# A change to a kernel

A Trainium2 kernel in Tile for eight cores. Each change is traced through the code before it is run; then its result is given, and at the end why.

## The inputs

From the reference program:

~~~python
D_MODEL = 2048
BATCH = 1
SEQ = 512
DEPTH = 1
CHUNK = 64
D_MIX = D_MODEL
SB_HEADS = 8
SB_HEAD_DIM = 128
D_SB = SB_HEADS * SB_HEAD_DIM
POOL_WINDOWS = (2, 4, 8, 16)
POOL_GROUPS = len(POOL_WINDOWS)
D_POOL = D_MIX - D_SB
POOL_GROUP = D_POOL // POOL_GROUPS
D_IN = 4 * D_SB + 2 * D_POOL
Q_BLOCK = 128
EPS = 1e-6
kernel_name = "hybrid_stickbreak_pool_block"
_drawn_inputs = setup_float32
def setup_float32(seed: int = 0) -> dict:
    key = jax.random.key(0)
    ks = jax.random.split(key, 8)
    x = jax.random.normal(ks[0], (BATCH, SEQ, D_MODEL), jnp.float32)
    pre_norm_gain = 1.0 + 0.05 * jax.random.normal(ks[1], (DEPTH, D_MODEL), jnp.float32)
    w_in = jax.random.normal(ks[2], (DEPTH, D_MODEL, D_IN), jnp.float32) * D_MODEL ** -0.5
    w_pool = jax.random.normal(ks[3], (DEPTH, POOL_GROUPS, POOL_GROUP, POOL_GROUP), jnp.float32) * POOL_GROUP ** -0.5
    pool_scale = 1.0 + 0.1 * jax.random.normal(ks[4], (DEPTH, D_POOL), jnp.float32)
    w_out = jax.random.normal(ks[5], (DEPTH, D_MIX, D_MODEL), jnp.float32) * D_MIX ** -0.5
    post_norm_gain = 1.0 + 0.05 * jax.random.normal(ks[6], (DEPTH, D_MODEL), jnp.float32)
    return {"x": x, "pre_norm_gain": pre_norm_gain, "w_in": w_in, "w_pool": w_pool,
            "pool_scale": pool_scale, "w_out": w_out, "post_norm_gain": post_norm_gain}
def setup_float32(seed=0):
    import zlib
    import numpy as np
    out = dict(_drawn_inputs(seed))
    spreads = {}
    factors = {}
    for name, (base, spread) in spreads.items():
        noise = np.random.default_rng([zlib.crc32(name.encode()), seed]).standard_normal(out[name].shape)
        drawn = base * np.exp(spread * noise) if base else spread * noise
        out[name] = __import__('jax').numpy.asarray(drawn.astype(out[name].dtype))
    for name, factor in factors.items():
        out[name] = (out[name] * factor).astype(out[name].dtype)
    return out
def setup_inputs():
    return {k: jnp.asarray(v).astype(jnp.bfloat16) for k, v in setup_float32(0).items()}
~~~

## The kernel

This version passes the check below.

~~~python
import numpy as np
import concourse.bass as bass
from concourse import mybir
from concourse.libnrt import PhysicalAddress, get_dma_mask_from_physical, logical_to_physical_core_id
BF = mybir.dt.bfloat16
F32 = mybir.dt.float32
ALU = mybir.AluOpType
ET = mybir.EngineType
ACT = mybir.ActivationFunctionType
S = 512
D = 2048
KT = 16
EPS = 1e-6
HALO = 16
def input_shard_spec():
    return {
        "x": (None, "hbm", None),
        "w_pool": (None, ("core_a", "core_b"), None, None),
        "pool_scale": (None, ("core_a", "core_b")),
        "w_out": (None, None, ("core_a", "core_b", "hbm")),
        "post_norm_gain": (None, ("core_a", "core_b", "hbm")),
    }
def _inv_count_table():
    tab = np.zeros((8, 257), np.float32)
    for c in range(8):
        w = 2 << (c // 2)
        t = np.arange(256) + 256 * (c % 2)
        tab[c, :256] = 1.0 / np.minimum(t + 1, w)
        tab[c, 256] = c % 2
    return tab
def _gather_plan():
    plan, arrivals = [], []
    for node in range(4):
        phys = [logical_to_physical_core_id(lg, node, trn_type="TRN2") for lg in range(128)]
        sends, counts = {}, {}
        for lg in range(128):
            src, dst = phys[lg], phys[lg - lg % 8]
            mask = get_dma_mask_from_physical(src, dst)
            mate = phys[lg ^ 1]
            back = get_dma_mask_from_physical(mate, src)
            sends[src] = (lg % 8, (dst, mask), (mate, get_dma_mask_from_physical(src, mate), bin(back).count("1")))
            if lg % 8:
                counts[dst, lg % 8 == 7] = counts.get((dst, lg % 8 == 7), 0) + bin(mask).count("1")
        plan.append(sends)
        arrivals.append(counts)
    return plan, arrivals
def kernel(tc, ins, outs):
    nc = tc.nc
    x, w_in, w_pool, w_out = ins["x"], ins["w_in"], ins["w_pool"], ins["w_out"]
    pre_gain, post_gain, pool_scale = ins["pre_norm_gain"], ins["post_norm_gain"], ins["pool_scale"]
    out = outs[0]
    pid = nc.partition_id()
    plan, arrivals = _gather_plan()
    inv_tab = nc.inline_tensor(_inv_count_table(), name="inv_count")
    with (
        tc.sbuf_pool(name="const", bufs=1) as cp,
        tc.sbuf_pool(name="work", bufs=1) as wp,
        tc.psum_pool(name="psum", bufs=6) as pp,
        tc.psum_pool(name="psum2", bufs=1) as pp2,
        tc.manual_schedule(engines={ET.PE, ET.Activation, ET.DVE, ET.Pool, ET.SP}),
    ):
        def ps(name, shape=(128, 512), dt=F32):
            return pp.tile(list(shape), dt, name=name, tag="ps")
        gain_r = cp.tile([16, 128], BF, name="gain_r")
        xt = cp.tile([128, 2, D], BF, name="xt")
        def load_x(t, h):
            nc.sync.dma_start(out=xt[:, t, h * 1024:(h + 1) * 1024], in_=x[0, t * 128:(t + 1) * 128, h * 1024:(h + 1) * 1024])
        load_x(0, 0)
        nc.scalar.dma_start(out=gain_r[:], in_=pre_gain[0].rearrange("(k p) -> k p", p=128))
        load_x(1, 0)
        load_x(0, 1)
        load_x(1, 1)
        def w_tile(name):
            return cp.tile([128, KT, 256], BF, name=name)
        def load_w(wt, col, pieces, ks=None):
            for a, b in ks or [(i * 4, i * 4 + 4) for i in pieces]:
                nc.sync.dma_start(out=wt[:, a:b, :],
                                  in_=w_in[0, a * 128:b * 128, bass.ds((pid // 2) * 256 + col, 256)].rearrange("(k p) c -> p k c", p=128))
        wk, wq, wv, wga, wu, wgb, wo = [w_tile(n) for n in ("wk", "wq", "wv", "wga", "wu", "wgb", "wo")]
        k_pieces = [(0, 2), (2, 4), (4, 8), (8, 12), (12, 14), (14, 16)]
        load_w(wk, 1024, None, k_pieces)
        load_w(wq, 0, range(4))
        load_w(wv, 2048, range(4))
        load_w(wga, 3072, range(2))
        warm = cp.tile([128, 512], BF, name="warm")
        nc.vector.memset(warm[:], 0.0)
        ones_b = cp.tile([128, 128], BF, name="ones_b")
        nc.gpsimd.memset(ones_b[:], 1.0)
        ident = cp.tile([128, 128], BF, name="ident")
        nc.gpsimd.affine_select(ident[:], ones_b[:], pattern=[[-1, 128]], compare_op=ALU.is_equal, fill=0.0, base=0, channel_multiplier=1)
        nones = cp.tile([128, 128], BF, name="nones")
        nc.gpsimd.memset(nones[:], -1.0)
        ntri = cp.tile([128, 128], BF, name="ntri")
        nc.gpsimd.affine_select(ntri[:], nones[:], pattern=[[-1, 128]], compare_op=ALU.is_gt, fill=0.0, base=0, channel_multiplier=1)
        epst = cp.tile([128, 1], F32, name="epst")
        nc.vector.memset(epst[:], EPS)
        ident_f = cp.tile([128, 128], F32, name="ident_f")
        nc.vector.tensor_copy(ident_f[:], ident[:])
        ones_f = cp.tile([128, 1], F32, name="ones_f")
        nc.vector.memset(ones_f[:], 1.0)
        mhalf = cp.tile([128, 2], F32, name="mhalf")
        nc.vector.memset(mhalf[:], -0.5)
        warm_ps = ps("warm_ps")
        def warm_up(n, c=512):
            for _ in range(n):
                nc.tensor.matmul(warm_ps[:, 0:c], warm[:, 0:128], warm[:, 0:c], start=True, stop=True)
        act_junk = cp.tile([128, 1], F32, name="act_junk")
        nc.scalar.activation(act_junk[:], epst[:], ACT.Square)
        pidv = nc.vector.partition_id()
        own, mate_v = pidv % 2, pidv * 0 + 1 - pidv % 2
        lag0 = 14 - (pidv // 2) * 2 - (pidv // 4) * 2 - (pidv // 6) * 6
        xT = cp.tile([128, KT, 256], BF, name="xT")
        er = cp.tile([128, 2, HALO], F32, name="er")
        xrB = cp.tile([128, 2, 256], BF, name="xrB")
        ssq = cp.tile([128, 2], F32, name="ssq")
        ms = cp.tile([128, 2], F32, name="ms")
        rs = cp.tile([128, 2], F32, name="rs")
        sq_junk = wp.tile([128, D], BF, name="sq_junk")
        rsb_t = cp.tile([128, 256], F32, name="rsb")
        rsb = rsb_t[:]
        gain_b0 = cp.tile([128, 8, 128], BF, name="gain_b0")
        gain_b1 = cp.tile([128, 8, 128], BF, name="gain_b1")
        def x_T(t, h):
            tp = ps("tp", (128, 8, 128), BF)
            for kk in range(8):
                k = h * 8 + kk
                nc.tensor.transpose(tp[:, kk, :], xt[:, t, k * 128:(k + 1) * 128], ident[:])
            return tp
        def x_evac(tp, t, h):
            nc.vector.tensor_tensor(xT[:, h * 8:(h + 1) * 8, t * 128:(t + 1) * 128],
                                    tp[:], (gain_b1 if h else gain_b0)[:], op=ALU.mult)
        def square(t):
            nc.scalar.activation(sq_junk[:], xt[:, t, :], ACT.Square, scale=float(D) ** -0.5, accum_out=ssq[:, t:t + 1])
        warm_up(5)
        gain_ps = ps("gain_ps", (128, 16), BF)
        nc.tensor.transpose(gain_ps[:], gain_r[:], ident[0:16, 0:16])
        gain = cp.tile([128, 16], BF, name="gain")
        nc.vector.tensor_copy(gain[:], gain_ps[:])
        nc.vector.tensor_copy(gain_b0[:], gain[:, 0:8].unsqueeze(2).to_broadcast([128, 8, 128]))
        nc.scalar.copy(gain_b1[:], gain[:, 8:16].unsqueeze(2).to_broadcast([128, 8, 128]))
        for h in range(2):
            for t in range(2):
                x_evac(x_T(t, h), t, h)
        square(0)
        square(1)
        def acc(dst_ps, lhs, rhs, k0=0, k1=KT):
            for k in range(k0, k1):
                nc.tensor.matmul(dst_ps, lhs(k), rhs(k), start=(k == 0), stop=(k == KT - 1))
        def xs(k, c0=0, c1=256):
            return xT[:, k, c0:c1]
        def wcol(w, h):
            return lambda k: w[:, k, h * 128:(h + 1) * 128]
        kq = cp.tile([128, 2, 2, 256], BF, name="kq")
        v = cp.tile([128, 4, 128], BF, name="v")
        sga = cp.tile([128, 2, 256], BF, name="sga")
        kq_snd = cp.tile([128, 2, 256], BF, name="kq_snd")
        v_snd = cp.tile([128, 2, 128], BF, name="v_snd")
        ga_snd = cp.tile([128, 256], BF, name="ga_snd")
        all_a = cp.tile([128, 2, 8, 256], BF, name="all_a")
        all_b0 = cp.tile([128, 8, 256], BF, name="all_b0")
        all_b1 = cp.tile([128, 2, 8, 128], BF, name="all_b1")
        ssq_o = cp.tile([128, 4], F32, name="ssq_o")
        all_q = cp.tile([128, 4, 8], F32, name="all_q")
        all_o = cp.tile([128, 4, 8, 256], BF, name="all_o")
        with tc.collective(
            replica_groups=[list(range(8))],
            shared_outs=[all_a[:], all_b0[:], all_b1[:], all_q[:], all_o[:], kq[:], v[:], sga[:], er[:], xrB[:]],
            sems=21,
        ) as cc:
            sems = cc.sems
            def swap(items):
                for arm in tc.SwitchCoreId([ET.Pool]):
                    rank, _, (mate, mask, back) = plan[arm.node_id_4][int(arm) % 128]
                    pa = PhysicalAddress.from_phys(mate)
                    for sem, dst, src, whole in items(rank):
                        cc.remote_dma(dst, src, remote_sem=sem, pid=pa.pnc, routing_id=pa.rid, dma_engine_mask=mask)
                    counts = {}
                    for sem, dst, src, whole in items(rank):
                        n, _, w = counts.get(id(sem), (0, sem, []))
                        counts[id(sem)] = (n + back, sem, w + [whole])
                    for n, sem, w in counts.values():
                        cc.wait_inc(sem, n, acquire=w)
            k_ps = pp2.tile([128, 2, 512], F32, name="k_ps", tag="ps2")
            for a, b in k_pieces:
                for h in range(2):
                    acc(k_ps[:, h, 0:256], wcol(wk, h), xs, a, b)
            nc.vector.tensor_scalar(ms[:], ssq[:], EPS, None, op0=ALU.add)
            nc.gpsimd.tensor_tensor(rs[:], ms[:], mhalf[:], op=ALU.pow)
            scale = 1.0 / float(np.sqrt(128.0))
            q_ps = ps("q_ps", (128, 2, 256))
            acc(q_ps[:, 0, :], wcol(wq, 0), xs, 0, 10)
            rp = ps("rp", (128, 2, 128))
            for t in range(2):
                hi = wp.tile([128, 128], BF, name="dg_hi", bufs=2)
                nc.vector.tensor_scalar(hi[:], ident_f[:], rs[:, t:t + 1], None, op0=ALU.mult)
                lo = wp.tile([128, 128], BF, name="dg_lo", bufs=2)
                nc.vector.scalar_tensor_tensor(lo[:], ident_f[:], rs[:, t:t + 1], hi[:], op0=ALU.mult, op1=ALU.subtract)
                for p, d in enumerate((hi, lo)):
                    nc.tensor.matmul(rp[:, t, :], ones_b[:], d[:], start=(p == 0), stop=(p == 1))
            nc.scalar.copy(rsb, rp[:].rearrange("p t c -> p (t c)"))
            acc(q_ps[:, 0, :], wcol(wq, 0), xs, 10, 16)
            acc(q_ps[:, 1, :], wcol(wq, 1), xs)
            nc.vector.tensor_tensor(kq_snd[:, 0:1, :], k_ps[:, bass.ds(mate_v, 1), 0:256], rsb.unsqueeze(1), op=ALU.mult)
            nc.vector.tensor_tensor(kq[:, bass.ds(own, 1), 0, :], k_ps[:, bass.ds(own, 1), 0:256], rsb.unsqueeze(1), op=ALU.mult)
            nc.vector.scalar_tensor_tensor(kq_snd[:, 1:2, :], q_ps[:, bass.ds(mate_v, 1), :], scale, rsb.unsqueeze(1), op0=ALU.mult, op1=ALU.mult)
            nc.vector.scalar_tensor_tensor(kq[:, bass.ds(own, 1), 1, :], q_ps[:, bass.ds(own, 1), :], scale, rsb.unsqueeze(1), op0=ALU.mult, op1=ALU.mult)
            swap(lambda rank: [
                (sems[11], kq[:, rank % 2, :, :], kq_snd[:], kq[:]),
            ])
            nc.gpsimd.memset(wga[:, 8, 0:1], 0.0)
            load_w(wga, 3072, range(2, 4))
            load_w(wu, 4096, range(2))
            for t in range(2):
                v_ps = ps("v_ps%d" % t, (128, 2, 128))
                acc(v_ps[:].rearrange("p h c -> p (h c)"), lambda k: xs(k, t * 128, t * 128 + 128), lambda k: wv[:, k, :])
                nc.vector.tensor_scalar(v_snd[:, t, :].unsqueeze(1), v_ps[:, bass.ds(mate_v, 1), :], rs[:, t:t + 1], None, op0=ALU.mult)
                nc.vector.tensor_scalar(v[:, bass.ds(own * 2 + t, 1), :], v_ps[:, bass.ds(own, 1), :], rs[:, t:t + 1], None, op0=ALU.mult)
            swap(lambda rank: [
                (sems[14], v[:, rank % 2 * 2:rank % 2 * 2 + 2, :], v_snd[:], v[:]),
                (sems[14], xrB[:, 0, :], xt[:, 0, (rank ^ 1) * 256:(rank ^ 1) * 256 + 256], xrB[:]),
                (sems[14], xrB[:, 1, :], xt[:, 1, (rank ^ 1) * 256:(rank ^ 1) * 256 + 256], xrB[:]),
            ])
            nc.gpsimd.memset(wu[:, 8, 0:1], 0.0)
            load_w(wu, 4096, range(2, 4))
            load_w(wgb, 5120, range(4))
            wpl = cp.tile([128, 2, 256], BF, name="wpl")
            nc.sync.dma_start(out=wpl[:], in_=w_pool[0, 0].rearrange("(i p) d -> p i d", p=128))
            psc_b = cp.tile([128, 2], BF, name="psc_b")
            nc.sync.dma_start(out=psc_b[:], in_=pool_scale[0].rearrange("(i p) -> p i", p=128))
            invc = cp.tile([128, 257], F32, name="invc")
            nc.sync.dma_start(out=invc[:], in_=inv_tab[bass.ds(pid, 1), :].to_broadcast([128, 257]))
            ga_ps = ps("ga_ps", (128, 2, 256))
            acc(ga_ps[:, 0, :], wcol(wga, 0), xs, 0, 4)
            sp, ls = [None] * 4, [None] * 4
            def diagonal(blk):
                nc.gpsimd.affine_select(blk, blk, pattern=[[1, 128]], compare_op=ALU.is_gt, fill=0.0, base=0, channel_multiplier=-1)
            for j in (3, 2, 1, 0):
                n = S - 128 * j
                zj = ps("z%d" % j)
                kj = kq[:, j // 2, 0, j % 2 * 128:j % 2 * 128 + 128]
                for h in range(j // 2, 2):
                    q0 = max(0, j * 128 - h * 256)
                    z0 = h * 256 + q0 - j * 128
                    nc.tensor.matmul(zj[:, z0:z0 + 256 - q0], kj, kq[:, h, 1, q0:256], start=True, stop=True)
                sp[j] = wp.tile([128, n], BF, name="sp%d" % j)
                nc.scalar.activation(sp[j][:], zj[:, 0:n], ACT.Softplus)
                diagonal(sp[j][:, 0:128])
                ls[j] = wp.tile([128, n], F32, name="ls%d" % j)
                nc.scalar.activation(ls[j][:], zj[:, 0:n], ACT.Softplus, scale=-1.0)
            ga_own = wp.tile([128, 256], F32, name="ga_own")
            ga_mate = wp.tile([128, 256], F32, name="ga_mate")
            th_own = wp.tile([128, 256], F32, name="th_own")
            th_mate = wp.tile([128, 256], F32, name="th_mate")
            acc(ga_ps[:, 0, :], wcol(wga, 0), xs, 4, 16)
            acc(ga_ps[:, 1, :], wcol(wga, 1), xs)
            later = [None, wp.tile([128, 384], BF, name="later1"), wp.tile([128, 256], BF, name="later2"), sp[3]]
            nc.vector.tensor_copy(later[2][:, 0:128], sp[2][:, 0:128])
            nc.vector.tensor_tensor(later[2][:, 128:], sp[2][:, 128:], sp[3][:], op=ALU.add)
            nc.vector.tensor_copy(later[1][:, 0:128], sp[1][:, 0:128])
            nc.vector.tensor_tensor(later[1][:, 128:], sp[1][:, 128:], later[2][:], op=ALU.add)
            nc.vector.scalar_tensor_tensor(ga_mate[:].unsqueeze(1), ga_ps[:, bass.ds(mate_v, 1), :], 0.5, rsb.unsqueeze(1), op0=ALU.mult, op1=ALU.mult)
            nc.scalar.activation(th_mate[:], ga_mate[:], ACT.Tanh)
            aw = [None] * 4
            for j in (3, 2, 1, 0):
                n = S - 128 * j
                lw = ps("lw%d" % j)
                nc.tensor.matmul(lw[:, 0:n], ntri[:], sp[j][:], start=True, stop=(j == 3))
                if j < 3:
                    nc.tensor.matmul(lw[:, 128:n], nones[:], later[j + 1][:], start=False, stop=True)
                lws = wp.tile([128, n], F32, name="lws%d" % j)
                nc.vector.tensor_tensor(lws[:], lw[:, 0:n], ls[j][:], op=ALU.subtract)
                aw[j] = wp.tile([128, n], BF, name="a%d" % j)
                nc.scalar.activation(aw[j][:], lws[:], ACT.Exp)
                diagonal(aw[j][:, 0:128])
                if j == 2:
                    nc.vector.scalar_tensor_tensor(ga_snd[:], th_mate[:], 1.0, ga_mate[:], op0=ALU.add, op1=ALU.mult)
                    swap(lambda rank: [(sems[15], sga[:, rank % 2, :], ga_snd[:], sga[:])])
                    nc.gpsimd.memset(wo[:, 0, 0:1], 0.0)
                    for h in (0, 1):
                        nc.sync.dma_start(out=wo[:, h * 8:(h + 1) * 8, :], in_=w_out[0, h * 1024:(h + 1) * 1024, :].rearrange("(k p) c -> p k c", p=128))
                    pgain = cp.tile([128, 256], BF, name="pgain")
                    nc.sync.dma_start(out=pgain[:], in_=post_gain[0:1, :].to_broadcast([128, 256]))
            nc.vector.scalar_tensor_tensor(ga_own[:].unsqueeze(1), ga_ps[:, bass.ds(own, 1), :], 0.5, rsb.unsqueeze(1), op0=ALU.mult, op1=ALU.mult)
            nc.scalar.activation(th_own[:], ga_own[:], ACT.Tanh)
            uT = wp.tile([128, 2, 256], F32, name="uT")
            cs = wp.tile([128, 2, HALO + 256], F32, name="cs")
            es = wp.tile([128, 2, HALO], F32, name="es")
            mix_p = wp.tile([128, 2, 256], BF, name="mix_p")
            mtmp = wp.tile([128, 2, 256], F32, name="mtmp")
            u_ps = [ps("u_ps%d" % i, (128, 256)) for i in range(2)]
            def u_eval(i):
                nc.vector.tensor_tensor(uT[:, i, :], u_ps[i][:], rsb, op=ALU.mult)
            def u_scan(i):
                nc.vector.tensor_tensor_scan(cs[:, i, HALO:], ones_f[:].to_broadcast([128, 256]), uT[:, i, :], 0.0, op0=ALU.mult, op1=ALU.add)
            def window(i):
                nc.vector.tensor_tensor(mtmp[:, i, HALO:], cs[:, i, 2 * HALO:], cs[:, i, bass.ds(lag0 + HALO, 256 - HALO)], op=ALU.subtract)
                nc.vector.scalar_tensor_tensor(mix_p[:, i, HALO:], mtmp[:, i, HALO:], invc[:, 255:256], uT[:, i, HALO:], op0=ALU.mult, op1=ALU.subtract)
            acc(u_ps[0][:], wcol(wu, 0), xs)
            u_eval(0)
            nc.vector.scalar_tensor_tensor(sga[:, bass.ds(own, 1), :], th_own[:].unsqueeze(1), 1.0, ga_own[:].unsqueeze(1), op0=ALU.add, op1=ALU.mult)
            u_scan(0)
            window(0)
            acc(u_ps[1][:], wcol(wu, 1), xs)
            u_eval(1)
            u_scan(1)
            nc.vector.tensor_tensor(es[:], cs[:, :, 256:], cs[:, :, HALO + 255:].to_broadcast([128, 2, HALO]), op=ALU.subtract)
            swap(lambda rank: [(sems[20], er[:], es[:], er[:])])
            mix_a = cp.tile([128, 2, 256], BF, name="mix_a")
            y_ps = [ps("y_ps%d" % h, (128, 256)) for h in range(2)]
            for h in range(2):
                for j in range(2 * h + 2):
                    a0 = max(0, h * 256 - j * 128)
                    n = (h + 1) * 256 - j * 128 - a0
                    nc.tensor.matmul(y_ps[h][:, 256 - n:], v[:, j, :], aw[j][:, a0:a0 + n], start=(j == 0), stop=(j == 2 * h + 1))
            for h in range(2):
                nc.vector.tensor_tensor(mix_a[:, h, :], y_ps[h][:], sga[:, h, :], op=ALU.mult)
                cc.remote_dma_broadcast_einops(all_a[:, h, :, :], mix_a[:, h, :], remote_sem=sems[h], repeat="R p f -> S p R f")
                cc.wait_inc(sems[h], 16, acquire=[all_a[:, h, :, :]])
            window(1)
            psc = cp.tile([128, 2], F32, name="psc")
            nc.vector.tensor_copy(psc[:], psc_b[:])
            thb = wp.tile([128, 2, 256], F32, name="thb")
            gyb = wp.tile([128, 2, 256], F32, name="gyb")
            gb = wp.tile([128, 2, 256], F32, name="gb")
            mix_b = cp.tile([128, 2, 256], BF, name="mix_b")
            gb_ps = [ps("gb_ps%d" % i, (128, 256)) for i in range(2)]
            yb_ps = [ps("yb_ps%d" % i, (128, 256)) for i in range(2)]
            def gate_b(i, c0, c1):
                nc.vector.scalar_tensor_tensor(gb[:, i, c0:c1], gb_ps[i][:, c0:c1], 0.5, rsb[:, c0:c1], op0=ALU.mult, op1=ALU.mult)
                nc.scalar.activation(thb[:, i, c0:c1], gb[:, i, c0:c1], ACT.Tanh)
            def scaled_b(i, c0, c1):
                nc.vector.scalar_tensor_tensor(gyb[:, i, c0:c1], yb_ps[i][:, c0:c1], psc[:, i:i + 1], gb[:, i, c0:c1], op0=ALU.mult, op1=ALU.mult)
            def gated_b(i, c0, c1):
                nc.vector.scalar_tensor_tensor(mix_b[:, i, c0:c1], thb[:, i, c0:c1], 1.0, gyb[:, i, c0:c1], op0=ALU.add, op1=ALU.mult)
            acc(gb_ps[0][:], wcol(wgb, 0), xs)
            gate_b(0, 0, 256)
            nc.vector.tensor_scalar(cs[:, :, 0:HALO], er[:], invc[:, 256:257], None, op0=ALU.mult)
            nc.vector.tensor_tensor(mtmp[:, :, 0:HALO], cs[:, :, HALO:2 * HALO], cs[:, :, bass.ds(lag0, HALO)], op=ALU.subtract)
            nc.vector.tensor_tensor(mtmp[:, :, 0:HALO], mtmp[:, :, 0:HALO], invc[:, 0:HALO].unsqueeze(1).to_broadcast([128, 2, HALO]), op=ALU.mult)
            nc.vector.tensor_tensor(mix_p[:, :, 0:HALO], mtmp[:, :, 0:HALO], uT[:, :, 0:HALO], op=ALU.subtract)
            nc.vector.scalar_tensor_tensor(gyb[:, 0, :], thb[:, 0, :], 1.0, gb[:, 0, :], op0=ALU.add, op1=ALU.mult)
            acc(gb_ps[1][:], wcol(wgb, 1), xs, 0, 12)
            for i in range(2):
                for c in range(2):
                    nc.tensor.matmul(yb_ps[i][:], wpl[:, c, i * 128:(i + 1) * 128], mix_p[:, c, :], start=(c == 0), stop=(c == 1))
            nc.vector.scalar_tensor_tensor(mix_b[:, 0, :], yb_ps[0][:], psc[:, 0:1], gyb[:, 0, :], op0=ALU.mult, op1=ALU.mult)
            cc.remote_dma_broadcast_einops(all_b0[:], mix_b[:, 0, :], remote_sem=sems[2], repeat="R p f -> S p R f")
            cc.wait_inc(sems[2], 16, acquire=[all_b0[:]])
            acc(gb_ps[1][:], wcol(wgb, 1), xs, 12, 16)
            gate_b(1, 0, 128)
            gate_b(1, 128, 256)
            nc.scalar.activation(act_junk[:], epst[:], ACT.Sqrt)
            for t in range(2):
                scaled_b(1, t * 128, t * 128 + 128)
                gated_b(1, t * 128, t * 128 + 128)
                cc.remote_dma_broadcast_einops(all_b1[:, t], mix_b[:, 1, t * 128:t * 128 + 128], remote_sem=sems[12 + t], repeat="R p f -> S p R f")
                cc.wait_inc(sems[12 + t], 16, acquire=[all_b1[:, t]])
            o_ps = [ps("o_ps%d" % t, (128, 256)) for t in range(4)]
            def out_a(t):
                for r in range(8):
                    nc.tensor.matmul(o_ps[t][:], all_a[:, t // 2, r, (t % 2) * 128:(t % 2) * 128 + 128], wo[:, r, :], start=(r == 0), stop=False)
            def out_b(t, i):
                for g in range(4):
                    r = 2 * g + t // 2
                    lhsT = all_b1[:, t % 2, r, :] if i else all_b0[:, r, t % 2 * 128:t % 2 * 128 + 128]
                    nc.tensor.matmul(o_ps[t][:], lhsT, wo[:, 8 + 2 * g + i, :], start=False, stop=(i == 1 and g == 3))
            out_a(0)
            out_a(2)
            out_b(0, 0)
            out_b(2, 0)
            out_b(0, 1)
            out_b(2, 1)
            for t in (1, 3):
                out_a(t)
                out_b(t, 0)
                out_b(t, 1)
            o_junk = wp.tile([128, 256], BF, name="o_junk")
            og = [wp.tile([128, 256], F32, name="og%d" % t) for t in range(4)]
            sm = wp.tile([128, 4], F32, name="sm")
            sd = wp.tile([128, 4], F32, name="sd")
            rso = wp.tile([128, 4], F32, name="rso")
            for arm in tc.SwitchCoreId([ET.Pool, ET.SP, ET.Activation, ET.DVE]):
                rank, (dst, mask), _ = plan[arm.node_id_4][int(arm) % 128]
                pa = PhysicalAddress.from_phys(dst)
                def square(t):
                    nc.scalar.activation(o_junk[:], o_ps[t][:], ACT.Square, scale=float(D) ** -0.5, accum_out=ssq_o[:, t:t + 1])
                    cc.remote_dma_broadcast_einops(all_q[:, t, :], ssq_o[:, t:t + 1], remote_sem=sems[3 + t], repeat="R p f -> S p (R f)")
                    cc.wait_inc(sems[3 + t], 16, acquire=[all_q[:, t, :]])
                def gained(t):
                    nc.vector.tensor_tensor(og[t][:], o_ps[t][:], pgain[:], op=ALU.mult)
                def root(t):
                    nc.vector.reduce_sum(sm[:, t:t + 1], all_q[:, t, :], axis=mybir.AxisListType.X)
                    nc.scalar.activation(sd[:, t:t + 1], sm[:, t:t + 1], ACT.Sqrt, bias=epst[:])
                def normed(t):
                    xr = xt[:, t % 2, rank * 256:(rank + 1) * 256] if t // 2 == rank % 2 else xrB[:, t % 2, :]
                    nc.vector.reciprocal(rso[:, t:t + 1], sd[:, t:t + 1])
                    nc.vector.scalar_tensor_tensor(all_o[:, t, 0, :], og[t][:], rso[:, t:t + 1], xr, op0=ALU.mult, op1=ALU.add)
                def send(t, pieces):
                    if rank:
                        cc.remote_dma(all_o[:, t, rank, :], all_o[:, t, 0, :], remote_sem=sems[(16 if rank == 7 else 7) + t],
                                      pid=pa.pnc, routing_id=pa.rid, dma_engine_mask=mask)
                        return
                    for last, cuts in ((False, pieces), (True, (7, 8))):
                        cc.wait_inc(sems[(16 if last else 7) + t], arrivals[arm.node_id_4][dst, last], acquire=[all_o[:, t, cuts[0]:cuts[-1], :]])
                        for c, d in zip(cuts, cuts[1:]):
                            nc.sync.dma_start(out=out[0, t * 128:(t + 1) * 128, c * 256:d * 256], in_=all_o[:, t, c:d, :].rearrange("p r f -> p (r f)"))
                square(0)
                gained(0)
                square(2)
                gained(2)
                root(0)
                root(2)
                normed(0)
                send(0, (0, 2, 3, 7))
                normed(2)
                square(1)
                gained(1)
                send(2, (0, 7))
                root(1)
                square(3)
                normed(1)
                send(1, (0, 7))
                gained(3)
                root(3)
                normed(3)
                send(3, (0, 7))
~~~

## The check

Each version is built for the chip and then run in the instruction-level simulator with its race detector on. The run must end, and the outputs must be finite and agree with the reference within bounds. A version can fail by a data race, a semaphore race, a deadlock, NaN or inf, wrong values, a read of memory that it has not written, or a refusal by the build. The simulator fills memory that was never written with NaN and refuses most reads of bytes that still belong to an earlier tile. Tile gives a tile its slot at its first write; tiles of one tag take their slots in the order in which the code first writes them, while other ready work may be reordered; a deadlock over slots is found when the kernel is built.

## Change 1, to the kernel above

~~~diff
--- before.py
+++ after.py
@@ -165,7 +165,7 @@
         with tc.collective(
             replica_groups=[list(range(8))],
             shared_outs=[all_a[:], all_b0[:], all_b1[:], all_q[:], all_o[:], kq[:], v[:], sga[:], er[:], xrB[:]],
-            sems=21,
+            sems=15,
         ) as cc:
             sems = cc.sems
             def swap(items):
@@ -216,9 +216,9 @@
                 nc.vector.tensor_scalar(v_snd[:, t, :].unsqueeze(1), v_ps[:, bass.ds(mate_v, 1), :], rs[:, t:t + 1], None, op0=ALU.mult)
                 nc.vector.tensor_scalar(v[:, bass.ds(own * 2 + t, 1), :], v_ps[:, bass.ds(own, 1), :], rs[:, t:t + 1], None, op0=ALU.mult)
             swap(lambda rank: [
-                (sems[14], v[:, rank % 2 * 2:rank % 2 * 2 + 2, :], v_snd[:], v[:]),
-                (sems[14], xrB[:, 0, :], xt[:, 0, (rank ^ 1) * 256:(rank ^ 1) * 256 + 256], xrB[:]),
-                (sems[14], xrB[:, 1, :], xt[:, 1, (rank ^ 1) * 256:(rank ^ 1) * 256 + 256], xrB[:]),
+                (sems[11], v[:, rank % 2 * 2:rank % 2 * 2 + 2, :], v_snd[:], v[:]),
+                (sems[11], xrB[:, 0, :], xt[:, 0, (rank ^ 1) * 256:(rank ^ 1) * 256 + 256], xrB[:]),
+                (sems[11], xrB[:, 1, :], xt[:, 1, (rank ^ 1) * 256:(rank ^ 1) * 256 + 256], xrB[:]),
             ])
             nc.gpsimd.memset(wu[:, 8, 0:1], 0.0)
             load_w(wu, 4096, range(2, 4))
@@ -274,7 +274,7 @@
                 diagonal(aw[j][:, 0:128])
                 if j == 2:
                     nc.vector.scalar_tensor_tensor(ga_snd[:], th_mate[:], 1.0, ga_mate[:], op0=ALU.add, op1=ALU.mult)
-                    swap(lambda rank: [(sems[15], sga[:, rank % 2, :], ga_snd[:], sga[:])])
+                    swap(lambda rank: [(sems[11], sga[:, rank % 2, :], ga_snd[:], sga[:])])
                     nc.gpsimd.memset(wo[:, 0, 0:1], 0.0)
                     for h in (0, 1):
                         nc.sync.dma_start(out=wo[:, h * 8:(h + 1) * 8, :], in_=w_out[0, h * 1024:(h + 1) * 1024, :].rearrange("(k p) c -> p k c", p=128))
@@ -304,7 +304,7 @@
             u_eval(1)
             u_scan(1)
             nc.vector.tensor_tensor(es[:], cs[:, :, 256:], cs[:, :, HALO + 255:].to_broadcast([128, 2, HALO]), op=ALU.subtract)
-            swap(lambda rank: [(sems[20], er[:], es[:], er[:])])
+            swap(lambda rank: [(sems[11], er[:], es[:], er[:])])
             mix_a = cp.tile([128, 2, 256], BF, name="mix_a")
             y_ps = [ps("y_ps%d" % h, (128, 256)) for h in range(2)]
             for h in range(2):
@@ -397,11 +397,11 @@
                     nc.vector.scalar_tensor_tensor(all_o[:, t, 0, :], og[t][:], rso[:, t:t + 1], xr, op0=ALU.mult, op1=ALU.add)
                 def send(t, pieces):
                     if rank:
-                        cc.remote_dma(all_o[:, t, rank, :], all_o[:, t, 0, :], remote_sem=sems[(16 if rank == 7 else 7) + t],
+                        cc.remote_dma(all_o[:, t, rank, :], all_o[:, t, 0, :], remote_sem=sems[14 if rank == 7 else 7 + t],
                                       pid=pa.pnc, routing_id=pa.rid, dma_engine_mask=mask)
                         return
                     for last, cuts in ((False, pieces), (True, (7, 8))):
-                        cc.wait_inc(sems[(16 if last else 7) + t], arrivals[arm.node_id_4][dst, last], acquire=[all_o[:, t, cuts[0]:cuts[-1], :]])
+                        cc.wait_inc(sems[14 if last else 7 + t], arrivals[arm.node_id_4][dst, last], acquire=[all_o[:, t, cuts[0]:cuts[-1], :]])
                         for c, d in zip(cuts, cuts[1:]):
                             nc.sync.dma_start(out=out[0, t * 128:(t + 1) * 128, c * 256:d * 256], in_=all_o[:, t, c:d, :].rearrange("p r f -> p (r f)"))
                 square(0)
~~~

### Trace

1. The hunks in order.
 - `sems=21` becomes `sems=15`, so legal indices are 0 to 14.
 - The second swap (`v`, `xrB[:, 0, :]`, `xrB[:, 1, :]`) moves from sems[14] to sems[11].
 - The gate swap (`sga`) moves from sems[15] to sems[11].
 - The halo swap (`er`) moves from sems[20] to sems[11].
 - The final send and its wait: rank 7 moves from `sems[16 + t]` to `sems[14]` for every t. Ranks 1 to 6 keep `sems[7 + t]`.
 - No tile, tag, PSUM bank, shape or operand changes.

2. Does any index leave the list? Uses after the change: `sems[h]` gives 0, 1; `all_b0` uses 2; `sems[3 + t]` gives 3 to 6; `7 + t` gives 7 to 10; all swaps use 11; `sems[12 + t]` with t in 0, 1 gives 12, 13; rank 7 uses 14. The highest is 14 of 15. The Python expression `14 if rank == 7 else 7 + t` parses as 14 or (7 + t), and `14 if last else 7 + t` parses the same way, so sender and waiter agree. Closed by the arithmetic.

3. Do the totals still match? A swap waits `n` per semaphore, with `back` added once per item. Here `back` is the bit count of the mate-to-self mask, so it equals what the mate's sends post. Write b for `back`. The swaps post b, 3b, b, b on sems[11], 6b in all, and the four waits ask for b, 3b, b, b. On sems[14] at rank 0, rank 7 posts m per t, with m = bin(mask).count("1"). The four waits ask for `arrivals[...][dst, True]`, which is m each. Every increment is consumed and none is missing, so no wait starves through a short count.

4. Does a deadlock arise from ordering? Each core's Pool stream issues its sends before its wait in each swap: `cc.remote_dma(...)` for all items, then `cc.wait_inc`. Core A's first wait needs core B's first send, which B issues before its own wait. The same holds for the later swaps. At rank 0 the waits for t = 0, 2, 1, 3 follow the order in which rank 7 calls `send`. No cycle appears.

5. Can different increments meet the first wait on sems[11]? Take a pair, cores 0 and 1, seen from core 0.
 - Core 0: send kq to 1; `wait_inc(sems[11], b, acquire=[kq[:]])`; later send v and xrB; `wait_inc(sems[11], 3b, ...)`.
 - Core 1 does the same towards 0.
 Core 1 may issue its v send after its own kq wait passes and `v_snd` is written. That wait shows only that core 0's kq has landed in core 1. It says nothing about core 1's kq having landed in core 0.

6. Is there some other edge that makes core 1's kq land in core 0 before core 1 sends v? Between the two swaps core 1's Pool runs `nc.gpsimd.memset(wga[:, 8, 0:1], 0.0)`, which touches only `wga`. `v_snd` is written by DVE from `v_ps` and `rs`, which depend on `wv`, `xT` and the norm. The xrB items read `xt`, which arrived by load. None of these reads `kq` in core 0 or a message that core 0 sends after its wait. `v_snd` is a tile separate from `kq_snd`, so no reuse of the source buffer forces completion of the first send. No acknowledgement exists. The question stays open in the bad direction.

7. Could the DMA hardware put the two sends in order? The Trainium skill's DMA page says that a semaphore increment is a strongly ordered write only with respect to earlier writes from the same SDMA engine. It also says that nothing orders DMAs across engines, and that two DMAs in flight on one semaphore can let a wait pass before the first has landed. The mask may name several engines: the code counts its bits rather than taking 1. If b is 2 or more, one engine can post its kq increment and then its v increments while another still owes kq. With b = 2, the first engine alone can post 1 + 3 = 4 increments, and core 0's wait for 2 is met with half of kq missing. If b were 1, one engine would post in order; the bit count is computed by `get_dma_mask_from_physical`, whose body is left out. The code itself supplies no cross-core order in either case.

8. What did separate semaphores do? Before the change, sems[11] could only be met by kq, sems[14] only by the three items of the second swap, and so on. Three items sharing sems[14] were harmless, since one wait took their total of 3b and covered all of them. The changed version puts partial waits on the shared counter, which is the different case.

9. The gate and halo swaps. Core 1 sends `ga_snd` after its Pool has passed its second wait. That again shows arrival at core 1, not at core 0. `ga_snd` depends on core 1's own `ga_mate` and `th_mate`. Core 0 may therefore still be in its 3b wait with some v or xrB share outstanding when ga increments come in. Then `er` against ga: `es` is built from `cs`, with no message from core 0 beyond its earlier sends. Both pairs repeat the pattern of step 5. A one-swap lead is possible; a two-swap lead is not, because core 1's next wait needs core 0's next send, which follows core 0's previous wait.

10. sems[14] at rank 0. Rank 7 runs `normed(0)`, `send(0, ...)`, `normed(2)`, `send(2, ...)`, and its `send` has no wait (`if rank: ... return`). Does `normed(2)` need something rank 0 does after its t = 0 wait? `root(2)` reads `all_q[:, 2, :]`, filled by each core's `square(2)`, which stands before `send(0, ...)` in rank 0's code. So rank 7's t = 2 send needs nothing that follows rank 0's wait for t = 0, and both tiles may be in flight on sems[14]. Rank 0's `wait_inc(sems[14], m, acquire=[all_o[:, 0, 7:8, :]])` can then be met by shares of t = 2, and the output DMA would read `all_o[:, 0, 7]` too early. For t = 1, `square(1)` in rank 0 stands before its `send(2, ...)`, so the same overlap holds there.

11. Ranks 1 to 6 on `sems[7 + t]`: six senders, one total per t, one wait for the total. A separate counter per t remains, so that part closes. The broadcast semaphores 0 to 6, 12 and 13 are untouched and each is waited on once.

12. Weighing. Indices, totals and the absence of a cycle close. The first exposed place is the kq wait on sems[11], which the mate's v and xrB increments can help to meet because no acknowledgement from the receiver precedes them. The later swaps and the four rank 7 tiles repeat the fault. Early reads of `kq` or `all_o` would be a consequence; the mixed increments on one wait come before them. The remaining doubt is whether the masks hold a single engine and same-engine order is credited. The forecast is a semaphore race.

Verdict before the run: it fails with a semaphore race (chance of passing: 13 in 100).

### Result

The version failed with a semaphore race.

~~~text
concourse.bass_interp.WorkerRaceCondition: Worker process crashed during simulation: 4 (exit code 1), 5 (exit code 1), 8 (exit code 1)
Worker 4 raised bass_rust.SemaphoreRace: PE (I-37915) waits for semaphore $112 collective_11_88 >= 16, which can be met by core 2 (I-345) (incremented it to 16) and also by core 2 (I-1427) (incremented it to 64): on hardware the wait may pass after either.
(The other workers' errors are in this exception's `raised`, and on stderr.)
~~~

## Trying a fix

Step 5 found this: on $112 collective_11_88, PE (I-37915)'s `kq` wait for 16 also accepts core 2 (I-1427)'s second-swap increment, reaching 64, instead of core 2 (I-345)'s. Steps 9 and 10 name the mends for `sga` and rank 7; `er` can stay, ordered through `sga`'s arrival.

~~~diff
--- before.py
+++ after.py
@@ -217,7 +217,7 @@
                 nc.vector.tensor_scalar(v[:, bass.ds(own * 2 + t, 1), :], v_ps[:, bass.ds(own, 1), :], rs[:, t:t + 1], None, op0=ALU.mult)
             swap(lambda rank: [
-                (sems[11], v[:, rank % 2 * 2:rank % 2 * 2 + 2, :], v_snd[:], v[:]),
-                (sems[11], xrB[:, 0, :], xt[:, 0, (rank ^ 1) * 256:(rank ^ 1) * 256 + 256], xrB[:]),
-                (sems[11], xrB[:, 1, :], xt[:, 1, (rank ^ 1) * 256:(rank ^ 1) * 256 + 256], xrB[:]),
+                (sems[14], v[:, rank % 2 * 2:rank % 2 * 2 + 2, :], v_snd[:], v[:]),
+                (sems[14], xrB[:, 0, :], xt[:, 0, (rank ^ 1) * 256:(rank ^ 1) * 256 + 256], xrB[:]),
+                (sems[14], xrB[:, 1, :], xt[:, 1, (rank ^ 1) * 256:(rank ^ 1) * 256 + 256], xrB[:]),
             ])
             nc.gpsimd.memset(wu[:, 8, 0:1], 0.0)
@@ -275,5 +275,5 @@
                 if j == 2:
                     nc.vector.scalar_tensor_tensor(ga_snd[:], th_mate[:], 1.0, ga_mate[:], op0=ALU.add, op1=ALU.mult)
-                    swap(lambda rank: [(sems[11], sga[:, rank % 2, :], ga_snd[:], sga[:])])
+                    swap(lambda rank: [(sems[3], sga[:, rank % 2, :], ga_snd[:], sga[:])])
                     nc.gpsimd.memset(wo[:, 0, 0:1], 0.0)
                     for h in (0, 1):
@@ -398,9 +398,9 @@
                 def send(t, pieces):
                     if rank:
-                        cc.remote_dma(all_o[:, t, rank, :], all_o[:, t, 0, :], remote_sem=sems[14 if rank == 7 else 7 + t],
+                        cc.remote_dma(all_o[:, t, rank, :], all_o[:, t, 0, :], remote_sem=sems[7 + t],
                                       pid=pa.pnc, routing_id=pa.rid, dma_engine_mask=mask)
                         return
-                    for last, cuts in ((False, pieces), (True, (7, 8))):
-                        cc.wait_inc(sems[14 if last else 7 + t], arrivals[arm.node_id_4][dst, last], acquire=[all_o[:, t, cuts[0]:cuts[-1], :]])
+                    cc.wait_inc(sems[7 + t], sum(arrivals[arm.node_id_4][dst, last] for last in (False, True)), acquire=[all_o[:, t, :, :]])
+                    for cuts in (pieces, (7, 8)):
                         for c, d in zip(cuts, cuts[1:]):
                             nc.sync.dma_start(out=out[0, t * 128:(t + 1) * 128, c * 256:d * 256], in_=all_o[:, t, c:d, :].rearrange("p r f -> p (r f)"))
~~~

Fifteen slots suffice. `er` follows the mate's wait on `kq`: the own write to `sga` waits for the mate's gate, sent after its scores. `sems[3]` takes `sga` before any `square(0)`, which needs every core's `mix_a`. `sems[14]` serves only the second swap, and each final tile has one wait for its full total. The new risks are the mixed swap and broadcast counts on `sems[3]` and the long cross-core ordering; both look closed, so a pass is likely. Chance of passing: 84 in 100.

The patched version passed the check.

The run confirms that the separated counts pass; no run tested a hunk alone, and the patched version was not run on a chip. It cures the fault with 15 semaphores. "name the mends" is false: steps 9 and 10 name the exposed places only. Rank 7's separate count is given up, so every store of a tile, the first `pieces` included, now waits for rank 7. The code shows no further place to mend.

## Why change 1 failed

The detector reports a remote increment that is ordered neither after the wait nor after the increments which the wait counted, whether it lands before or after. As used here, `cc.wait_inc` itself holds no engine. Before the change the second swap had its own semaphore. Change 1 puts its increments on `sems[11]` beside those of `kq`, and nothing orders them after the receiver's wait on `kq` or after all the increments of `kq`.

The Trainium skill warns that partial increments of two DMAs can pass a wait early. On a chip the wait could so be met while part of `kq` is still owed; change 1 was not run on one, so no such early read was observed.

The trace in hindsight. The forecast was right. Steps 5 and 6 decided it: no receiver acknowledgement precedes the mate's v and xrB sends.

Step 5, "after its own kq wait passes", is false: `cc.wait_inc` does not hold Pool here. Step 9, "after its Pool has passed its second wait", is false likewise. Step 4 also puts the wait in the Pool stream; its finding of no cycle stands. Step 9, "a two-swap lead is not", is false: `ga_snd` needs kq's arrival at the sender, not v's, so swap 3 can leave while the receiver still awaits kq.

Step 7 rested on a left-out mask body; the result settles `back` at 16. Step 10's rank 7 sharing of `sems[14]` is not named by the message. The patched version lacks it: all ranks use `sems[7 + t]`, with one wait for each tile.

To carry over. When successive remote transfers are merged onto one semaphore with partial waits, check that each later increment is ordered after the receiver's earlier wait, or after the increments which that wait counts; the sender's own `cc.wait_inc` for the same swap supplies neither order.
